# A change to a kernel

A Trainium2 kernel in Tile. Each change is traced through the code before it is run; then its result is given, and at the end why.

## The inputs

From the reference program:

~~~python
D_MODEL = 1024
BATCH = 1
SEQ = 1024
DEPTH = 1
HEAD_DIM = 64
N_HEADS = 4
BRANCH_W = N_HEADS * HEAD_DIM
N_BRANCH = 4
Q_BLOCK = 128
CMP_BLOCK = 32
SEL_BLOCK = 64
SEL_TOPK = 16
NSA_WINDOW = 512
SWA_WINDOW = 128
SWA_KV_HEADS = 2
RET_CHUNK = 128
RMS_EPS = 1e-6
LN_EPS = 1e-5
NEG_INF = -1e30
TINY = 1e-30
FORCED_SCORE = 1e4
IN_WIDTHS = (
    BRANCH_W, 6 * HEAD_DIM, 3 * N_HEADS, BRANCH_W,
    BRANCH_W, SWA_KV_HEADS * HEAD_DIM, SWA_KV_HEADS * HEAD_DIM, BRANCH_W,
    BRANCH_W, BRANCH_W, BRANCH_W, BRANCH_W,
    BRANCH_W, BRANCH_W, BRANCH_W, BRANCH_W,
)
IN_W = sum(IN_WIDTHS)
IN_OFFSETS = tuple(int(v) for v in np.cumsum(IN_WIDTHS)[:-1])
D_MIX = D_MODEL
D_CONF = D_MIX // 4
D_ATT = D_MIX // 4
D_SC = D_MIX // 4
D_POOL = D_MIX - D_CONF - D_ATT - D_SC
N_ATT_HEADS = D_ATT // HEAD_DIM
CONF_KERNEL = 31
SC_KERNEL = 3
POOL_WINDOWS = (2, 4, 8, 16)
N_POOL_GROUPS = len(POOL_WINDOWS)
POOL_GROUP_DIM = D_POOL // N_POOL_GROUPS
D_FF = 4 * D_MODEL
def setup_inputs(seed=0):
    out = dict(first_inputs(seed))
    for name, value in second_inputs(seed + 1).items():
        if name != "x":
            out[name + "_2"] = value
    return out
def setup_inputs(seed=0):
    import zlib
    import numpy as np
    out = dict(_drawn_inputs(seed))
    spreads = {}
    factors = {'b_ada': 3.53,
     'norm_g': 3.641,
     'cmp_pos': 8.0,
     'sink': 200.0,
     'b_forget_2': 8.0,
     'conf_ln_g_2': 3.643,
     'conf_ln_b_2': 21.35,
     'pool_scale_2': 2.775,
     'g_ple_pre_2': 5.764}
    for name, (base, spread) in spreads.items():
        noise = np.random.default_rng([zlib.crc32(name.encode()), seed]).standard_normal(out[name].shape)
        drawn = base * np.exp(spread * noise) if base else spread * noise
        out[name] = jnp.asarray(drawn.astype(out[name].dtype))
    for name, factor in factors.items():
        out[name] = (out[name] * factor).astype(out[name].dtype)
    return out
~~~

## The kernel

This version passes the check below. Parts that the changes do not touch are left out, as marked.

~~~python
from contextlib import ExitStack
import numpy as np
import concourse.bass as bass
import concourse.tile as tile
from concourse import mybir
from concourse._compat import with_exitstack
F32 = mybir.dt.float32
F32R = mybir.dt.float32r
AF = mybir.ActivationFunctionType
ALU = mybir.AluOpType
AX = mybir.AxisListType
PSUM = bass.MemoryType.PSUM
DRAM = bass.MemoryType.DRAM
P = 128
S = 1024
D = 1024
NT = S // P
KC = D // P
NEG = -1e30
# ... lines 20 to 26 stand in the diff
    f = np.float32
    p = np.arange(P)[:, None]
    c = {}
    rel = p + 896 - np.arange(1024)[None, :]
    c["trel"] = np.where(rel >= 0, -rel, NEG)
    rel = p + 512 - np.arange(640)[None, :]
    c["wrel"] = np.where((rel >= 0) & (rel < 512), -rel, NEG)
    rel = p + 128 - np.arange(256)[None, :]
    b = np.where((rel >= 0) & (rel < 128), -rel, NEG)
    c["brel"], c["brel2"] = b[:, :128], b[:, 128:]
    t = (np.arange(NT)[None, :, None] * P + p[:, :, None])
    dist = t - (np.arange(32)[None, None, :] * 32 + 31)
    c["crel"] = np.where(dist >= 0, -dist, NEG).reshape(P, 256)
    lg = np.log(f(1.0) - np.asarray(2.0 ** (-5.0 - np.arange(4)), f)).astype(f)
    i = np.arange(P)
    diff = (i[None, :] - i[:, None]).astype(f)
    c["dm"] = np.concatenate([np.where(diff >= 0, np.exp(lg[h] * np.maximum(diff, 0)), 0) for h in range(4)], 1)
    xi = np.exp(lg[:, None] * (i + 1)[None, :].astype(f)).astype(f)
    c["xi"] = np.concatenate([np.repeat(xi[2 * q:2 * q + 2], 64, axis=0) for q in range(2)], 1)
    zeta = np.exp(lg[:, None] * (P - 1 - i)[None, :].astype(f)).astype(f)
    c["zeta"] = np.repeat(zeta.T, 64, axis=1)
    c["ident"] = np.eye(P)
    c["causal"] = np.where(p >= np.arange(P)[None, :], 0.0, NEG)
    c["nsl"] = np.tile(-np.asarray(SLOPES), (P, 1))
    c["isl"] = np.tile(1.0 / np.asarray(SLOPES), (P, 1))
    c["valid"] = (p >= 31).astype(f)
    gch = np.exp(lg * f(P)).astype(f)
    c["gch"] = np.stack([np.repeat(gch[2 * q:2 * q + 2], 64) for q in range(2)], 1)
    w = np.stack([np.repeat(np.asarray([2, 4]), 64), np.repeat(np.asarray([8, 16]), 64)], 1)
    c["invw"] = 1.0 / w
    c["icnt"] = np.concatenate([1.0 / np.minimum(np.arange(16)[None, :] + 1, w[:, q:q + 1]) for q in range(2)], 1)
    c["neg1"] = np.full((P, 2), -1.0)
    out = []
    for names in (_C1, _C2):
        a = np.concatenate([np.asarray(c[n], f) for n, _ in names], axis=1)
        assert a.shape == (P, sum(k for _, k in names))
        out.append(np.ascontiguousarray(a, f))
    return out
@with_exitstack
def hybrid_then_mix_kernel(ctx: ExitStack, tc, I, c1, c2, out, dbg=None, upto=99):
    nc = tc.nc
    ve, ac, po, pe, sy = nc.vector, nc.scalar, nc.gpsimd, nc.tensor, nc.sync
    dbg = dbg or {}
    main = ctx.enter_context(tc.tile_pool(name="main", bufs=1))
    ps = ctx.enter_context(tc.tile_pool(name="ps", bufs=1, space=PSUM))
    dram = ctx.enter_context(tc.tile_pool(name="dram", bufs=1, space=DRAM))
    NBLK, NW = _T["NBLK"], _T["NW"]
    uid = [0, 0]
    cur = [main]
    def nm(s):
        uid[0] += 1
        return f"{s}_{uid[0]}"
    def blk(dt=F32, shape=(P, 1024)):
        return main.tile(list(shape), dt, name=nm("blk"), tag="blk", bufs=NBLK)
    def tmp(tag, n, bufs=2, dt=F32):
        return cur[0].tile([P, n], dt, name=nm(tag), tag=tag, bufs=bufs)
    def small(n, tag="sm", bufs=12):
        return main.tile([P, n], F32, name=nm(tag), tag=f"{tag}{n}", bufs=bufs)
    def bank(tag, bufs):
        return ps.tile([P, 512], F32, name=nm(tag), tag=tag, bufs=bufs)
    def mmb():
        return bank("mm", _T["MM"])
    def stb():
        return bank("s", _T["SB"])
    def trb():
        return bank("t", _T["TB"])
    def obk():
        return bank("o", _T["OB"])
# ... lines 95 to 114 left out
    def copy(dst, src, eng, scale=None):
        if eng == "a":
# ... lines 117 to 120 left out
    def sub_lo(lo, x, hi, eng="v", scale=1.0):
        if eng == "p":
            po.tensor_tensor(lo, x, hi.bitcast(F32), op=ALU.subtract)
        else:
            ve.scalar_tensor_tensor(out=lo, in0=x, scalar=scale, in1=hi.bitcast(F32), op0=ALU.mult, op1=ALU.subtract)
    def const_tile(src, names, tag):
        n = sum(k for _, k in names)
# ... lines 128 to 134 left out
    class W:
        pass
    def split_w(w, raws, per, n, tag, bufs, hieng, loeng):
        for b, raw in raws:
            hi = main.tile([P, per, n], F32R, name=nm("wh"), tag=tag, bufs=bufs or NW)
            lo = main.tile([P, per, n], F32R, name=nm("wl"), tag=tag, bufs=bufs or NW)
            with stream(_T["STW"], -20000000):
              copy(hi[:], raw[:], pick("whi", hieng or _T["WHI"]))
              sub_lo(lo[:], raw[:], hi[:], pick("wlo", loeng or (_T["WLO2"] if uid[1] else _T["WLO"])))
            w.h[b] = hi
            w.l[b] = lo
    def load_w(srcs, n, kc=KC, per=None, tag="w", bufs=None, hieng=None, loeng=None, dma=None, order=None):
# ... lines 147 to 151 left out
        for i, b in enumerate(order):
            raw = main.tile([P, per, n], F32, name=nm("wr"), tag=tag, bufs=bufs or NW)
# ... lines 154 to 156 left out
            if len(raws) == _T["SG"] or i == len(order) - 1:
# ... lines 158 to 164 left out
    class A:
        def __init__(self, nk=KC):
            self.nk = nk
            self.h = [[None] * ((nk + 1) // 2) for _ in range(2)]
            self.l = [[None] * ((nk + 1) // 2) for _ in range(2)]
# ... lines 170 to 178 left out
    def mm3(dst, items):
        n = len(items)
        for i, (sh, sl, mh, ml) in enumerate(items):
            pe.matmul(dst, sh, mh, start=(i == 0), stop=False)
            pe.matmul(dst, sh, ml, start=False, stop=False)
            last = pe.matmul(dst, sl, mh, start=False, stop=(i == n - 1))
        return last
# ... lines 186 to 189 left out
    def conv_steps(n):
        for _ in range(n):
            if convs:
                if next(convs[0], "end") == "end":
                    convs.pop(0)
                elif _T["CALT"]:
                    convs.append(convs.pop(0))
    def product_done(last):
        conv_steps(_T["CPP"])
# ... lines 199 to 203 left out
        for e in due:
            pend.remove(e)
            with tc.issue_after(last.ins):
                e[1]()
    def gemm_T(dst, w, c0, a, half, ks=None):
        return mm3(dst, [(w.hi(k, c0, c0 + P), w.lo(k, c0, c0 + P), a.hi(k, half), a.lo(k, half))
                         for k in (ks or range(a.nk))])
    def gemm_N(dst, a, t, w, c0, c1, ks=None):
# ... lines 212 to 227 left out
    for _, ap, o, n in vecs:
# ... lines 229 to 236 left out
    for name, _, _, n in vecs:
        V[name] = cols[:, o:o + n]
        o += n
    def rstd_of(dst, ss, n, eps, m=1):
        ve.tensor_scalar(dst, ss, 1.0 / n, eps, op0=ALU.mult, op1=ALU.add)
        po.tensor_tensor(dst, dst, mhalf[:, :m], op=ALU.pow)
# ... lines 243 to 249 left out
    cur[0] = start.enter_context(tc.tile_pool(name="st", bufs=1))
    x = I["x"][0]
    prev = [None]
    def load(dst, src):
        if prev[0] is None:
            d = sy.dma_start(dst, src)
        else:
            with tc.issue_after(prev[0].ins):
# ... lines 258 to 262 left out
    def proj_load(half, dma):
        pin[half] = blk(F32, (P, 4, 256))
        dma(pin[half][:], I["p_2"][0, 0].rearrange("(t p) n -> p t n", p=P)[:, half * 4:half * 4 + 4, :])
        if not wproj:
            class Q:
                dma_start = staticmethod(dma)
            wproj.append(load_w([(kview(I["w_ple_proj_2"][0]), 0)], 1024, kc=2, dma=Q, **(dict(tag="blk", bufs=NBLK) if _T["PWT"] and dma is load else {})))
    def proj(half, early=False):
# ... lines 271 to 273 left out
        pT = A(2)
# ... lines 275 to 281 left out
        for t in range(4 * half, 4 * half + 4):
            if early:
                proj_rows[t] = blk()
            for n in range(2):
# ... lines 286 to 288 left out
                if early:
                    copy(proj_rows[t][:, cs], m[:], pick("pe", _T["PSE"]), 0.5)
# ... lines 291 to 296 left out
    hT = A()
# ... lines 298 to 324 left out
    def x_mod1(half, kp, j, src):
        k = 2 * kp + j
        a_, s_ = mod[:, 16 + k:17 + k], mod[:, k:k + 1]
        dst = xT[half, kp][:, j, :]
        ac.activation(hT.hi(k, half), src, AF.Identity, scale=a_, bias=s_)
        ve.tensor_scalar(dst, src, a_, s_, op0=ALU.mult, op1=ALU.add)
        sub_lo(hT.lo(k, half), dst, hT.hi(k, half), "vp"[j])
# ... lines 332 to 342 left out
    ve.scalar_tensor_tensor(out=sc[:], in0=sc[:], scalar=1.0, in1=V["c"], op0=ALU.add, op1=ALU.mult)
# ... lines 344 to 348 left out
    def ada(c0, n, new_u, new_w, dma, side=(), new_t=None):
# ... lines 350 to 352 left out
        for k in range(KC):
# ... lines 354 to 357 left out
            if k in side:
                t = u2 if k == min(side) else new_t()
                ac.activation(t, wk, AF.Copy, scale=sc[:, k:k + 1])
                if k > min(side):
                    po.tensor_tensor(u2, u2, t, op=ALU.add)
# ... lines 363 to 370 left out
    def ada_cols(c0):
        us = ada(c0, 256, st_tile("adau", 6, [256]), st_tile("wada", _T["WB"], [4, 256]), load, _T["PEA"], st_tile("adat", 2, [256]))
        c = slice(c0 // P, c0 // P + 2)
        for m in range(2):
            for j, u in enumerate(us):
                pe.matmul(aps[:, c.start + m:c.start + m + 1], u[:, m * P:(m + 1) * P], ones[:], start=(j == 0),
                          stop=(j == len(us) - 1), skip_group_check=True)
# ... lines 378 to 381 left out
    if _T["PSX"]:
        x_load(0)
    for hf in range(_T["PS"]):
        proj_load(hf, load)
    if not _T["PSX"]:
        x_load(0)
    for c in _T["PO"]:
        if c == "x":
            x_norm(0)
        elif c in "01" and int(c) < _T["PS"]:
            proj(int(c), True)
    first_w, first_b = [], [mmb(), mmb(), stb(), stb()]
    def first_load(b):
        for q in range(2):
            w = wcols(2700 + 256 * q, order=(b,), dma=InOrder, hieng="a", loeng=_T["LW"])
# ... lines 397 to 401 left out
    for kp in range(4):
        if kp in _T["FW"]:
            first_load(_T["FW"].index(kp))
        with stream(_T["STA"], -30000000):
            ada_cols(kp * 256)
        for c in _T["PO2"].get(kp, ""):
            if c == "x":
                x_norm(0)
            elif int(c) < _T["PS"]:
                proj(int(c), True)
        with stream(_T["STA"], -30000000):
            ada_cols(1024 + kp * 256)
            x_mod(0, [kp])
            if kp == 3 and _T["XN1"]:
                if _T["XL"] == 3:
                    x_load(1)
                x_norm(1)
        if kp + 10 in _T["FW"]:
            first_load(_T["FW"].index(kp + 10))
# ... lines 421 to 427 left out
        if kp == _T["XL"] and (kp < 3 or not _T["XN1"]):
# ... lines 429 to 449 left out
    def const_group(c0, names):
        t = cur[0].tile([P, 1024], F32, name=nm("cst"), tag="cst", bufs=2)
        n = sum(k for _, k in _C1 if _ in names)
# ... lines 453 to 462 left out
    def z_half(a, w, half, evac, ms=(0, 1)):
        for m in ms:
            b = mmb()
            last = gemm_T(b[:], w, m * P, a, half)
            with stream(_T["STE"], -10000000):
                evac(b, m, half)
            product_done(last)
# ... lines 470 to 476 left out
    class Y:
# ... lines 478 to 488 left out
        def gate(self, p):
# ... lines 490 to 493 left out
            def evac(b, m, half):
# ... lines 495 to 498 left out
                po.tensor_tensor(y, y, t[:], op=ALU.mult)
# ... lines 500 to 504 left out
    def fill(n=1):
        for _ in range(n):
            if fillers:
                fillers.pop(0)()
    pre_d, pre_todo = {}, [(b, g) for b in _T["PREO"] for g in range(4)]
    def pre(n=1):
        for b_, g in pre_todo[:n]:
            wm = kview(I["w_merge"][0, b_])
            w = load_w([(wm[:, :, g * 256:(g + 1) * 256], 0)], 256)
            for half in range(2):
                for m in range(2):
                    b = mmb()
                    last = gemm_T(b[:], w, m * P, hT, half)
                    with stream(_T["STE"], -10000000):
# ... lines 519 to 523 left out
                    product_done(last)
        del pre_todo[:n]
    def branch_d():
        qT, kT = [blk(), blk()], [blk(), blk()]
        for half in range(2):
            if half:
                if not _T["XN1"]:
                    x_norm(1)
                start.close()
                cur[0] = att1.enter_context(tc.tile_pool(name="att1", bufs=1))
                if _T["AG"] == 0:
# ... lines 535 to 549 left out
        ve.tensor_scalar(g2, g2, 0.5, 0.5, op0=ALU.mult, op1=ALU.add)
        const_group(2176, ("dm", "xi", "zeta"))
        if _T["AG"] == 1:
# ... lines 553 to 559 left out
        po.memset(Rt[:], 0.0)
        Rb = [[Rt[:, 2 * p + q, :] for q in range(2)] for p in range(2)]
        for n in range(NT):
# ... lines 563 to 566 left out
            for hh in range(2):
# ... lines 568 to 571 left out
                sT = cur[0].tile([P, 256], F32, name=nm("Pm"), tag="Pm", bufs=_T["PM"])
# ... lines 573 to 575 left out
            if n:
                qx = cur[0].tile([P, 256], F32, name=nm("qx"), tag="kz", bufs=2)
                for p in range(2):
                    (po if _T["QXP"] else ve).tensor_tensor(qx[:, p * P:(p + 1) * P], qT[p][:, cs], C1["xi"][:, p * P:(p + 1) * P], op=ALU.mult)
# ... lines 580 to 611 left out
            po.tensor_tensor(rs[:], rs[:], mhalf[:, :4], op=ALU.pow)
            yt = cur[0].tile([P, 256], F32, name=nm("Pm"), tag="Pm", bufs=_T["PM"])
            for h in range(4):
                ve.tensor_scalar(yt[:, h * 64:(h + 1) * 64], ops[:, h * 64:(h + 1) * 64], mv[:, h, 0:1], rs[:, h:h + 1],
                                 op0=ALU.subtract, op1=ALU.mult)
# ... lines 617 to 621 left out
            for c in _T["FD"].get(n, ""):
                dict(g=pre, p=lambda: proj(0), P=lambda: proj(1), a=ada_gate, b=ada_gate_sum)[c]()
# ... lines 624 to 632 left out
    def k_tiles():
        kh, kl = [blk(F32R), blk(F32R)], [blk(F32R), blk(F32R)]
        for hh in range(2):
            po.memset(kl[hh][64 - hh * 64:128 - hh * 64, :].bitcast(F32), 0.0)
# ... lines 637 to 650 left out
    def scores(qs, kh, kl, i, lo, diag=None):
        n = i - lo + 1
        for c0 in range(0, n, 4):
# ... lines 654 to 658 left out
            last = diag is not None and c0 + w // P == n
            pe.matmul(b[:, :w], qs[:, qc], kl[:, ks], start=False, stop=not last)
            if last:
                pe.matmul(b[:, w - P:w], diag[0][:], diag[1][:], start=False, stop=True)
            yield b, c0 * P, w
    def pv(dst, Pm, n, lo, v, start=True, stop=True):
        for c0 in range(0, n, 4):
# ... lines 666 to 669 left out
            PT = cur[0].tile([P, 4, 2, P], F32R, name=nm("PT"), tag="PT", bufs=_T["PTB"])
            t3 = tp[:, :w * P].rearrange("p (j q) -> p j q", q=P)
            copy(PT[:, :w, 0, :], t3, pick("pt", _T["PTH"]))
# ... lines 673 to 676 left out
    def join(dst, o_):
# ... lines 678 to 683 left out
        po.tensor_tensor(dst, dst, u[:], op=ALU.add)
    def softmax_pair(i, lo, qs, kh, kl, bias, slopes, heads, sink=None, weight=None, diag=None, new=None, norm=None):
# ... lines 686 to 689 left out
        for hh in range(2):
            Pm = new() if new else cur[0].tile([P, 1024], F32, name=nm("Pm"), tag="Pm", bufs=_T["PM"])
# ... lines 692 to 715 left out
        for hh in range(2):
            copy(Ps[hh][:, :n * P], Ps[hh][:, :n * P], pick("norm", norm or _T["NORM"]), rd[:, hh:hh + 1])
# ... lines 718 to 749 left out
    def attend(y, setup, tile_of, works):
# ... lines 751 to 753 left out
        todo = dict(m=fill, g=pre, q=q, z=lambda: y.gate(len(y.h)))
        for p in range(2):
            y.pair()
            for i in range(NT):
                with stream(_T["ST1"], -1000000):
# ... lines 759 to 764 left out
    def branch_b():
# ... lines 766 to 769 left out
        kd = [(blk(F32R), blk(F32R)) for _ in range(2)]
# ... lines 771 to 780 left out
        def tile_of(p, i, qs):
# ... lines 782 to 787 left out
            for hh in range(2):
                pv(o_[:, hh * 256:(hh + 1) * 256], Ps[hh], i - lo + 1, lo, v.at(p))
            y.put(p, i, o_)
        return attend(y, lambda p: q_pair(908, p), tile_of, _T["FB"])
    def branch_a():
# ... lines 793 to 827 left out
        ve.scalar_tensor_tensor(out=h2, in0=t[:64, :64], scalar=1.0, in1=hid[0:64, :64], op0=ALU.add, op1=ALU.mult)
# ... lines 829 to 857 left out
        def tile_of(p, i, qs):
# ... lines 859 to 892 left out
            Pw = softmax_pair(i, lo, qs, [kw[0]] * 2, [kw[1]] * 2,
                               [C1["wrel"][:, (4 - (i - lo)) * P:]] * 2, nsl, hd, weight=gw(2), new=blk if _T["PWB"] else None)
            for hh in range(2):
# ... lines 896 to 898 left out
                pv(dst, Ps[hh], i + 1, 0, v.at(0), start=False, stop=False)
                pv(dst, Pw[hh], i - lo + 1, lo, v.at(1), start=False)
            y.put(p, i, o_)
        return attend(y, lambda p: q_pair(0, p), tile_of, _T["FA"])
    def branch_c():
# ... lines 904 to 920 left out
        def tile_of(p, i, ops):
# ... lines 922 to 924 left out
            for hh in range(2):
                f = cur[0].tile([P, 1024], F32, name=nm("Pm"), tag="Pm", bufs=_T["PM"])
                be = cur[0].tile([P, 1024], F32, name=nm("Pm"), tag="Pm", bufs=_T["PM"])
# ... lines 928 to 930 left out
                for tl, fv in ((f, 1.0), (be, 0.0)):
                    po.affine_select(out=tl[:, n - P:n], in_=tl[:, n - P:n], pattern=[[-1, P]], compare_op=ALU.is_gt,
# ... lines 933 to 935 left out
                (ve if hh else po).tensor_tensor(be[:, :n - 1], be[:, :n - 1], f[:, 1:n], op=ALU.mult)
                pv(o_[:, hh * 256:(hh + 1) * 256], be, i + 1, 0, v[0].at(2 * p + hh))
            y.put(p, i, o_)
        return attend(y, setup, tile_of, _T["FC"])
    acc_d = [[[dram.tile([P, 512], F32, name=f"acc{b}_{m}_{q}", tag=f"acc{b}_{m}_{q}", bufs=1) for q in range(2)]
              for m in range(KC)] for b in range(3)]
    gT = A()
    def merge(bi, y, step):
# ... lines 944 to 946 left out
        def group(g):
# ... lines 948 to 952 left out
            for half in range(2):
                for m in range(2):
# ... lines 955 to 961 left out
                    else:
                        gp = mmb()
                        gemm_T(gp[:], w, m * P, hT, half)
                        with stream(_T["STE"], -10000000):
# ... lines 966 to 968 left out
                    with stream(_T["STE"], -10000000):
                        if step == 0:
                            ve.scalar_tensor_tensor(out=acc[:], in0=t[:], scalar=1.0, in1=bp[:], op0=ALU.add, op1=ALU.mult)
                        else:
                            ve.scalar_tensor_tensor(out=t[:], in0=t[:], scalar=1.0, in1=bp[:], op0=ALU.add, op1=ALU.mult)
                            po.tensor_tensor(acc[:], t[:], acc[:], op=ALU.add)
# ... lines 975 to 982 left out
            fillers.append(lambda g=g: group(g))
    gate = main.tile([P, 8, 12], F32, name="agate", tag="agate", bufs=1)
    yd = branch_d()
    if _T["AG"] == 2:
        ada_gate()
    if "b" not in str(_T["FD"]):
        ada_gate_sum()
    for pq in range(2):
        for hf in range(2):
            dump(f"yd_{pq}_{hf}", yd.hi(pq, hf).bitcast(F32))
    if upto <= 1:
        return
    merge(3, yd, 0)
    ya = branch_a()
    fill(4)
    for pq in range(2):
        for hf in range(2):
            dump(f"ya_{pq}_{hf}", ya.hi(pq, hf).bitcast(F32))
    if upto <= 3:
        return
    merge(0, ya, 1)
    yc = branch_c()
    fill(4)
    for pq in range(2):
        for hf in range(2):
            dump(f"yc_{pq}_{hf}", yc.hi(pq, hf).bitcast(F32))
    merge(2, yc, 2)
    yb = branch_b()
    fill(4)
    merge(1, yb, 3)
    fill(4)
    for k in range(8):
        for hf in range(2):
            dump(f"mg_{k}_{hf}", gT.hi(k, hf).bitcast(F32))
    if upto <= 4:
        return
    att1.close()
# ... lines 1020 to 1031 stand in the diff
            for kp in (2 * g, 2 * g + 1):
                src = tp[:, (kp - 2 * g) * 256:(kp - 2 * g) * 256 + 256].rearrange("p (k t) -> p k t", k=2)
                copy(dst.h[half][kp][:, :, o:o + P], src, "a")
                sub_lo(dst.l[half][kp][:, :, o:o + P], src, dst.h[half][kp][:, :, o:o + P], "v")
    def ot(n=1024, bufs=3, tag="ot"):
        return cur[0].tile([P, n], F32, name=nm(tag), tag=f"{tag}{n}", bufs=bufs)
    def pre_norm(src, gb, scr):
        ss = small(1)
        sumsq(ss[:], src, scr)
        r = small(1)
        rstd_of(r[:], ss[:], D, 1e-6)
        ve.scalar_tensor_tensor(out=scr, in0=src, scalar=r[:, 0:1], in1=gb, op0=ALU.mult, op1=ALU.mult)
        return scr
    def half_w(w_ap, n, in_blk, order=None):
        return load_w([(w_ap[:, :, n * 512:(n + 1) * 512], 0)], 512, order=order, **(dict(tag="blk", bufs=NBLK) if in_blk else {}))
    def out_phase(a, w, evac0, finish, ks=None, early=()):
        for t in range(NT):
            for n in range(t in early, 2):
                m = mmb()
                last = gemm_N(m[:], a, t, w[n], 0, 512, ks)
                evac0(t, n, m)
                product_done(last)
            finish(t)
    hT2 = A()
    xt, xns = {}, {}
    ph = ctx.enter_context(ExitStack())
    cur[0] = ph.enter_context(tc.tile_pool(name="out1", bufs=1))
    ssq = [cur[0].tile([P, 2], F32, name=f"ssq{t}", tag=f"ssq{t}", bufs=1) for t in range(NT)]
    row = {}
    def bcast(ap):
        t = ot(1024, 3, "gb")
        ac.dma_start(t[:], ap)
        return t
    gb = bcast(gate_d[:])
    fg = bcast(I["final_g"].rearrange("(o n) -> o n", o=1).to_broadcast([P, 1024]))
    gp = bcast(I["g_mix_pre_2"].to_broadcast([P, 1024]))
    def evac_out1(t, n, m):
        cs = slice(n * 512, (n + 1) * 512)
# ... lines 1070 to 1075 left out
        po.tensor_tensor(r, xt[t][:, cs], r, op=ALU.add)
        sumsq(ssq[t][:, n:n + 1], r, xt[t][:, cs])
    def finish_out1(t):
# ... lines 1079 to 1082 left out
        X = row[t]
        ve.scalar_tensor_tensor(out=X[:], in0=X[:], scalar=r[:, 0:1], in1=fg[:], op0=ALU.mult, op1=ALU.mult)
# ... lines 1085 to 1087 left out
        xn = pre_norm(X[:], gp[:], ot(1024, 2, "xn")[:])
        later(3, lambda: to_T(hT2, t, xn))
# ... lines 1090 to 1092 left out
    mix = A()
# ... lines 1094 to 1133 left out
    us, accs = [], [blk(), blk()]
    def conv(m, half):
        for l in range(31):
            tap(accs[m], us[m], l, dwc[:, m, 30 - l:31 - l], l == 0, half * 512, half * 512 + 512)
            yield
    first, conf_evac = [], []
    for m in range(2):
        u, w, evac = conf_group(m)
        us.append(u)
# ... lines 1143 to 1148 left out
    ph.close()
    if upto <= 5:
        return
    ph = ctx.enter_context(ExitStack())
    cur[0] = ph.enter_context(tc.tile_pool(name="att2", bufs=1))
# ... lines 1154 to 1169 left out
    ve.scalar_tensor_tensor(out=fe[:], in0=f2, scalar=-1.0, in1=f2, op0=ALU.mult, op1=ALU.min)
    ac.activation(fe[:], fe[:], AF.Exp)
    ac.activation(fe[:], fe[:], AF.Ln, bias=1.0)
    ve.scalar_tensor_tensor(out=f2, in0=f2, scalar=0.0, in1=fe[:], op0=ALU.min, op1=ALU.subtract)
    cF, lf, on = [cur[0].tile([4, 1024], F32, name=nm("Pm"), tag="Pm", bufs=_T["PM"]) for _ in range(3)]
    po.memset(on[:], 1.0)
# ... lines 1176 to 1180 left out
    ve.tensor_tensor_scan(out=cF[:], data0=on[:], data1=lf[:], initial=0.0, op0=ALU.mult, op1=ALU.add)
# ... lines 1182 to 1192 left out
    def attention(p):
# ... lines 1194 to 1196 left out
        for i in range(NT):
            with stream(_T["ST2"], -100000):
                o_ = obk()
                Ps = softmax_pair(i, 0, qs, kh, kl, bias, C2["neg1"], [1.0, 1.0], diag=(identR, causR),
                                  norm=_T["NORM2"], new=blk if 8 * p + i >= _T["PB"] else None)
                for hh in range(2):
                    pv(o_[:, hh * 256:(hh + 1) * 256], Ps[hh], i + 1, 0, vF.at(2 * p + hh))
                join(y32[2 + p][:, i * P:(i + 1) * P], o_)
            yield
    def conf_rest():
        wp = W()
        raw = main.tile([P, 2, 256], F32, name=nm("wr"), tag="w", bufs=NW)
        hi, lo = [cur[0].tile([P, 2, 256], F32R, name=nm("wp"), tag="wp", bufs=2) for _ in range(2)]
# ... lines 1210 to 1214 left out
        sa = A(2)
        for half in range(2):
            sa.alloc(half, 0)
            vv = blk(F32, (P, 2, 512))
            for q in range(4):
# ... lines 1220 to 1229 left out
                po.tensor_tensor(r[:], r[:], mhalf[:, :1], op=ALU.pow)
                xc = tmp("xc", 256)
                ve.tensor_scalar(xc[:], tp[:, :256], mv[:, 0:1], r[:, 0:1], op0=ALU.subtract, op1=ALU.mult)
# ... lines 1233 to 1239 left out
            for m in range(2):
# ... lines 1241 to 1244 left out
                sub_lo(sa.lo(m, half), vv[:, m, :], sa.hi(m, half), _T["CLO"])
# ... lines 1246 to 1253 left out
    def split_mix(k, halves=(0, 1)):
        for half in halves:
# ... lines 1256 to 1258 left out
            sub_lo(mix.lo(k, half), y32[k][:, cs], mix.hi(k, half), "pv"[half])
# ... lines 1260 to 1275 left out
    def pooling():
        bd = cur[0].tile([P, 2, P], F32, name="bd", tag="bd", bufs=1)
        po.memset(bd[:], 0.0)
# ... lines 1279 to 1281 left out
        gs = [blk(), blk()]
        z_group(hT2, wcols2(2052), lambda b, m, half: copy(gs[m][:, half * 512:(half + 1) * 512], b[:], "a"))
        for m in range(2):
            g = gs[m]
            s0, s1 = g, blk()
            steps = (1, 2) if m == 0 else (1, 2, 4, 8)
            def shift_add(eng, dst, src, l, r=slice(0, P)):
                eng.tensor_tensor(dst[r, l:], src[r, :S - l], src[r, l:], op=ALU.add)
                copy(dst[r, :l], src[r, :l], "v")
            s2 = blk()
            shift_add(po, s1, g, 1)
            if m == 0:
                lo_, hi_ = slice(0, 64), slice(64, 128)
                shift_add(po, s2, s1, 2, hi_)
                ve.tensor_copy(s2[lo_, :], s1[lo_, :])
                fin, fre = s2, s1
            else:
                lo_, hi_ = slice(0, 64), slice(64, 128)
                shift_add(po, s2, s1, 2)
                shift_add(po, s1, s2, 4)
                shift_add(po, s2, s1, 8, hi_)
                ve.tensor_copy(s2[lo_, :], s1[lo_, :])
                fin, fre = s2, s1
            ve.scalar_tensor_tensor(out=fre[:, 16:], in0=fin[:, 16:], scalar=C2["invw"][:, m:m + 1], in1=g[:, 16:],
                                    op0=ALU.mult, op1=ALU.subtract)
# ... lines 1307 to 1332 left out
    steps = dict(A=attention(0), B=attention(1), c=conf_rest(), e=out_early())
    works = dict(g=load_gains, s0=lambda: short_conv(0), s1=lambda: short_conv(1), t=lambda: conv_steps(140), q=second_qk, p=pooling)
# ... lines 1335 to 1341 left out
    w_half, ks_o = [None, None], [2 * b + j for b in _T["KS"] for j in range(2)]
# ... lines 1343 to 1345 left out
    def out_weights():
        w_half[0] = half_w(w_o, 0, False, _T["KS"])
    works["w"] = out_weights
    for n in _T["WORK"].split():
        for _ in range(int(n[1:]) if n[0] in "ABce" and n[1:] else 1):
            works[n[0] if n[0] in steps else n]()
        conv_steps(_T["CS"] if n[0] in "A" else 0)
    for k in range(8):
        for hf in range(2):
            dump(f"{('conf', 'att', 'sc', 'pool')[k // 2]}_{k % 2}_{hf}", mix.hi(k, hf).bitcast(F32))
    ph.close()
    uid[1] = 0
    if upto <= 6:
        return
    hn = A()
    mlp = ctx.enter_context(ExitStack())
    keep = mlp.enter_context(tc.tile_pool(name="keep", bufs=1))
    ph = ctx.enter_context(ExitStack())
    cur[0] = ph.enter_context(tc.tile_pool(name="out2", bufs=1))
# ... lines 1365 to 1375 left out
    def finish_out2(t):
# ... lines 1377 to 1380 left out
        X = xt[t]
# ... lines 1382 to 1386 left out
        xn = pre_norm(X[:], gpre[:], ot(1024, 2, "xn")[:])
        xns[t] = xn
        if t < NT - 2:
            sy.dma_start(xn_d[t][:], xn)
        if t < 4:
            later(3, lambda: to_T(hn, t, xn))
    out_phase(mix, [w_half[0] or half_w(w_o, 0, False, _T["KS"]), half_w(w_o, 1, True, _T["KS"])], evac_out2, finish_out2,
# ... lines 1394 to 1396 left out
    mlp_o = {i: [dram.tile([P, 2, 512], F32, name=f"s{i}_{q}", tag=f"s{i}_{q}", bufs=1) for q in range(NG // 2)]
             for i in ("a11", "a12", "a22", "s1", "s2", "s3", "s4")}
    def chunks(hi, lo):
        return lambda k: (hi[k // 2][:, k % 2, :], lo[k // 2][:, k % 2, :])
    def product(dst, w, x, first):
        for k in range(4):
# ... lines 1403 to 1405 left out
            last = pe.matmul(dst, wl, xh, start=False, stop=k == 3, skip_group_check=True)
        return last
    def t_pair(t):
        o = t * P
        if t + 4 < NT - 2:
            xb = main.tile([P, 1024], F32, name=nm("wr"), tag="w", bufs=NW)
# ... lines 1412 to 1417 left out
        k1, k2 = slice(0, 512), slice(512, 1024)
        ve.tensor_tensor(d[:, k1], xb[:, k1], xa[:, k1], op=ALU.subtract)
        ve.tensor_tensor(e[:, k1], xb[:, k2], d[:, k1], op=ALU.subtract)
        ve.tensor_tensor(d[:, k2], xb[:, k2], xb[:, k1], op=ALU.subtract)
        ve.tensor_tensor(e[:, k2], xa[:, k2], e[:, k1], op=ALU.subtract)
        for name, src in (("t1", d[:, k1]), ("b22", xb[:, k2]), ("t2", e[:, k1]), ("t3", d[:, k2]), ("t4", e[:, k2])):
            if name not in parts:
                parts[name] = [[blk(F32R, (P, 2, 512)) for _ in range(2)] for _ in range(2)]
            hi, lo = parts[name]
            tp = trb()
            for q in range(4):
                transpose(tp[:, q * P:(q + 1) * P], src[:, q * P:(q + 1) * P], ident)
            for kp in range(2):
                s3 = tp[:, kp * 256:kp * 256 + 256].rearrange("p (k t) -> p k t", k=2)
                copy(hi[kp][:, :, o:o + P], s3, "a")
                sub_lo(lo[kp][:, :, o:o + P], s3, hi[kp][:, :, o:o + P], "v")
            yield
    parts = {}
    def right(name):
        if name in ("b11", "b21"):
            k0 = 4 * (name == "b21")
            return lambda k: (hn.hi(k0 + k, 0), hn.lo(k0 + k, 0))
        return chunks(*parts[name])
    def up_p1(pa, a, wa):
        last = product(a[:], lambda k: wa(k), right("b11"), True)
        copy(pa[:, 0], a[:], "a")
        product_done(last)
    def relu2(x):
        ac.activation(x, x, AF.Square)
    def up_p2(pa, a, wa):
        last = product(a[:], lambda k: wa(4 + k), right("b21"), False)
        ac.activation(pa[:, 1], a[:], AF.Relu)
        relu2(pa[:, 1])
        product_done(last)
    def up_tile():
        return keep.tile([P, 2, 512], F32, name=nm("pa"), tag="pa", bufs=4)
    units = (u for t in range(4) for u in t_pair(t))
# ... lines 1455 to 1460 stand in the diff
        up_p1(pa, a, wa)
        sy.dma_start(p1_d[g][:], pa[:, 0])
        next(units, None)
        up_p2(pa, a, wa)
# ... lines 1465 to 1476 stand in the diff
        return main.tile([P] + list(shape), dt, name=nm("wh"), tag="w", bufs=NW)
    def us_tile():
        return cur[0].tile([P, 512], F32, name=nm("us"), tag="us", bufs=6)
    def up_group(g, hook):
        rf = cur[0].tile([P, 8, 256], F32, name=nm("wu"), tag="wu", bufs=2)
        for fh in range(2):
            c0 = fh * 2048 + g * P
            sy.dma_start(rf[:, :, fh * P:(fh + 1) * P], w_up[:, :, c0:c0 + P])
        a11, a12, a21, a22 = rf[:, :4, :P], rf[:, 4:, :P], rf[:, :4, P:], rf[:, 4:, P:]
        f23, f14 = wslot((2, 4, P), F32), wslot((2, 4, P), F32)
        ve.tensor_tensor(f14[:, 0], a21, a22, op=ALU.add)
        ve.tensor_tensor(f23[:, 0], f14[:, 0], a11, op=ALU.subtract)
        ve.tensor_tensor(f23[:, 1], a11, a21, op=ALU.subtract)
        ve.tensor_tensor(f14[:, 1], a12, f23[:, 0], op=ALU.subtract)
        led = g in LED
        pa = up_tile()
        if led:
            sy.dma_start(pa[:, 0], p1_d[g][:])
            sy.dma_start(pa[:, 1], mlp_o["a11"][g // 2][:, g % 2, :])
        else:
            ha, la = wslot((8, P)), wslot((8, P))
            copy(ha[:], rf[:, :, :P], "a")
            sub_lo(la[:], rf[:, :, :P], ha[:])
            wa = lambda k: (ha[:, k], la[:, k])
            a = mmb()
            up_p1(pa, a, wa)
        h23, s23 = wslot((2, 4, P)), wslot((2, 4, P))
        copy(h23[:], f23[:], "a")
        sub_lo(s23[:], f23[:], h23[:])
        h14, s14 = wslot((2, 4, P)), wslot((2, 4, P))
        b, c = stb(), trb()
        ub = blk(F32, (P, 2, 512))
        def p6():
            last = product(b[:], lambda k: (h23[:, 0, k], s23[:, 0, k]), right("t2"), True)
            with tc.issue_after(ve.tensor_tensor(ub[:, 0], b[:], pa[:, 0], op=ALU.add).ins):
                hook()
            product_done(last)
        def p7():
            last = product(b[:], lambda k: (h23[:, 1, k], s23[:, 1, k]), right("t3"), False)
            ve.tensor_tensor(ub[:, 1], b[:], pa[:, 0], op=ALU.add)
            product_done(last)
        def p5():
            copy(h14[:], f14[:], "a")
            sub_lo(s14[:], f14[:], h14[:])
            last = product(c[:], lambda k: (h14[:, 0, k], s14[:, 0, k]), right("t1"), True)
            if led:
                q5 = us_tile()
                copy(q5[:], c[:], "a")
            else:
                ve.tensor_tensor(ub[:, 1], c[:], ub[:, 1], op=ALU.add)
            product_done(last)
            return q5 if led else None
        def p4():
            h22 = wslot((2, 4, P))
            copy(h22[:, 0], a22, "a")
            sub_lo(h22[:, 1], a22, h22[:, 0])
            last = product(b[:], lambda k: (h22[:, 0, k], h22[:, 1, k]), right("t4"), False)
            ve.tensor_tensor(pa[:, 0], b[:], pa[:, 0], op=ALU.add)
            product_done(last)
        def p3():
            last = product(c[:], lambda k: (h14[:, 1, k], s14[:, 1, k]), right("b22"), False)
            ve.tensor_tensor(ub[:, 0], c[:], ub[:, 0], op=ALU.add)
            product_done(last)
        p6()
        if led:
            q5 = p5()
            p7()
            ve.tensor_tensor(ub[:, 1], q5[:], ub[:, 1], op=ALU.add)
            p3()
            p4()
        else:
            up_p2(pa, a, wa)
            sy.dma_start(mlp_o["a11"][g // 2][:, g % 2, :], pa[:, 1])
            p7()
            p5()
            p4()
            p3()
        for x_ in (ub[:, 1], pa[:, 0], ub[:, 0]):
# ... lines 1555 to 1564 stand in the diff
    raws, left = {}, {}
    def load_raws(stage, fh, nh):
        for q in range(4):
            t = blk(F32, (P, 2, 512))
            k0 = fh * 16 + stage * 8 + 2 * q
            sy.dma_start(t[:], w_down[:, k0:k0 + 2, nh * 512:(nh + 1) * 512])
            raws[stage, fh, nh, q] = t
    def load_left(stage, name, q):
        if (stage, name, q) not in left:
            left[stage, name, q] = blk(F32, (P, 2, 512))
            sy.dma_start(left[stage, name, q][:], mlp_o[name][stage * 4 + q][:])
        return left.pop((stage, name, q)) if q is not None else None
    def first_left(name):
        for q in range(4):
            t = load_left(0, name, q)
            left[0, name, q] = t
    led, rest = list(LED), list(range(LED[0]))
    seq = []
    while rest:
        seq.append(rest.pop(0))
        if len(led) > 3:
            seq.append(led.pop(0))
    seq += led
    hooks = {led[0]: lambda: load_raws(0, 0, 0), led[1]: lambda: load_raws(0, 0, 1),
             led[2]: lambda: (first_left("a11"), load_raws(0, 1, 1), first_left("s2"), load_raws(0, 1, 0))}
    for g in seq:
        up_group(g, hooks.get(g, lambda: None))
    ph.close()
    mlp.close()
    ph = ctx.enter_context(ExitStack())
    cur[0] = ph.enter_context(tc.tile_pool(name="mlp", bufs=1))
    def ple_weights(n):
        src, w = kview(I["w_ple_gate_2"][0])[:, :, n * 512:(n + 1) * 512], W()
        w.h, w.l = {}, {}
        for b in range(4):
            raw = blk(F32, (P, 2, 512))
            sy.dma_start(raw[:], src[:, 2 * b:2 * b + 2, :])
            w.h[b], w.l[b] = [blk(F32R, (P, 2, 512)) if n else wslot((2, 512)) for _ in range(2)]
            copy(w.h[b][:], raw[:], "a")
            sub_lo(w.l[b][:], raw[:], w.h[b][:])
        w.hi = lambda k, c0, c1: w.h[k // 2][:, k % 2, c0:c1]
        w.lo = lambda k, c0, c1: w.l[k // 2][:, k % 2, c0:c1]
        return w
    def bcast2(ap):
        t = blk()
        ac.dma_start(t[:], ap)
        return t
    acc = [ot(1024, 8, "acc") for _ in range(NT)]
    hg = A()
    gains = {}
    def finish_mlp(t):
        if not gains:
            gains["post"] = bcast2(I["g_mlp_post_2"].to_broadcast([P, 1024]))
            gains["pre"] = bcast2(I["g_ple_pre_2"].to_broadcast([P, 1024]))
        X = blk()
        sy.dma_start(X[:], h2_d[t][:])
        ss = small(1)
        sumsq(ss[:], acc[t][:], ot(1024, 1, "scr")[:])
        r = small(1)
        rstd_of(r[:], ss[:], D, 1e-6)
        ve.scalar_tensor_tensor(out=acc[t][:], in0=acc[t][:], scalar=r[:, 0:1], in1=gains["post"][:], op0=ALU.mult, op1=ALU.mult)
        ve.tensor_tensor(acc[t][:], acc[t][:], X[:], op=ALU.add)
        if "h3" in dbg:
            sy.dma_start(dbg["h3"][t * P:(t + 1) * P, :], acc[t][:])
        return pre_norm(acc[t][:], gains["pre"][:], X[:])
    n1, n2 = slice(0, 512), slice(512, 1024)
    order = (("a11", "b11"), ("s2", "t2"), ("s3", "t3"), ("a22", "t4"), ("s1", "t1"), ("s4", "b22"), ("a12", "b21"))
    def add(dst, a, b, op=ALU.add):
        ve.tensor_tensor(dst, a, b, op=op)
    def evac_down(stage, i, b, j):
        lo_, hi_ = acc[j], acc[j + 4]
        c11, c12, c21, c22 = lo_[:, n1], lo_[:, n2], hi_[:, n1], hi_[:, n2]
        if stage == 0:
            if i == 0:
                copy(c11, b, "a")
            elif i == 1:
                add(c12, b, c11)
            elif i == 2:
                add(c22, b, c12)
            elif i == 3:
                add(c21, b, c22)
            elif i == 4:
                add(c22, b, c22)
                add(c12, b, c12)
            elif i == 5:
                add(c12, b, c12)
            else:
                add(c11, b, c11)
            return
        if i == 0:
            run[j] = cur[0].tile([P, 512], F32, name=nm("run"), tag="run", bufs=4)
            copy(run[j][:], b, "a")
            add(c11, b, c11)
        elif i == 1:
            add(run[j][:], b, run[j][:])
            add(c12, run[j][:], c12)
        elif i == 2:
            add(run[j][:], b, run[j][:])
            add(c22, run[j][:], c22)
            add(c21, run[j][:], c21)
        elif i == 3:
            add(c21, b, c21)
        elif i == 4:
            add(c22, b, c22)
            add(c12, b, c12)
        elif i == 5:
# ... lines 1671 to 1692 stand in the diff
                    ts["t4", q] = ts["t2", q]
                T = {"b11": b11, "b22": b22, "b21": b21}.get(tn) or ts[tn, q]
                S_ = load_left(stage, sn, q)
                sh, sl, th, tl = (wslot((2, 512)) for _ in range(4))
                copy(sh[:], S_[:], "a")
                copy(th[:], T[:], "a")
                sub_lo(sl[:], S_[:], sh[:])
                sub_lo(tl[:], T[:], th[:])
                for c in range(2):
                    first, stop = q == 0 and c == 0, q == 3 and c == 1
                    for j in range(4):
                        ts_ = slice(j * P, (j + 1) * P)
                        d = banks[j][:]
# ... lines 1706 to 1713 stand in the diff
            if stage == 1 and i == 4:
                for t in range(4, 8):
                    xn4[t] = finish_mlp(t)
    w_ple[0] = ple_weights(0)
    for t in range(4):
        xn = finish_mlp(t)
        later(4 + 2 * t, lambda t=t, xn=xn: to_T(hg, t, xn))
    lpost = bcast2(I["g_ple_post_2"].to_broadcast([P, 1024]))
    ssq = [cur[0].tile([P, 3], F32, name=f"sst{t}", tag=f"sst{t}", bufs=1) for t in range(NT)]
    last_t = 3
    row, xt = {}, {}
    pieces = lambda t: [(0, 512), (512, 768), (768, 1024)] if t == last_t else [(0, 512), (512, 1024)]
    def evac_ple(t, j, c0, c1, m):
        cs = slice(c0, c1)
        if t not in row:
            row[t] = blk()
            xt[t] = blk()
            sy.dma_start(xt[t][:], proj_d[t][:])
        r = row[t][:, cs]
        e = xt[t][:, cs]
        ac.activation(r, m, AF.Tanh, scale=0.5)
        ve.scalar_tensor_tensor(out=r, in0=r, scalar=1.0, in1=e, op0=ALU.add, op1=ALU.mult)
        sumsq(ssq[t][:, j:j + 1], r, e)
        (po if _T["PLP"][j] == "p" else ve).tensor_tensor(r, r, lpost[:, cs], op=ALU.mult)
    def finish_ple(t):
        n = len(pieces(t))
        s_ = small(1)
        ve.tensor_tensor(s_[:], ssq[t][:, 0:1], ssq[t][:, 1:2], op=ALU.add)
        if n == 3:
            ve.tensor_tensor(s_[:], s_[:], ssq[t][:, 2:3], op=ALU.add)
        r = small(1)
        rstd_of(r[:], s_[:], D, 1e-6)
        for c0 in (0, 512):
            cs = slice(c0, c0 + 512)
            rw = row[t][:, cs]
            ve.scalar_tensor_tensor(out=rw, in0=rw, scalar=r[:, 0:1], in1=acc[t][:, cs], op0=ALU.mult, op1=ALU.add)
            sy.dma_start(out[t * P:(t + 1) * P, cs], rw)
# ... lines 1751 to 1753 left out
    for t, j in todo:
        c0, c1 = pieces(t)[j]
        m = mmb()
        last = gemm_N(m[:, :c1 - c0], hg, t, w_ple[c0 // 512], c0 % 512, c0 % 512 + c1 - c0)
        evac_ple(t, j, c0, c1, m[:, :c1 - c0])
        product_done(last)
# ... lines 1760 to 1762 left out
    ph.close()
# ... lines 1764 to 1782 left out
~~~

## The check

Each version is built for the chip and then run in the instruction-level simulator with its race detector on. The run must end, and the outputs must be finite and agree with the reference within bounds. A version can fail by a data race, a semaphore race, a deadlock, NaN or inf, wrong values, a read of memory that it has not written, or a refusal by the build. The simulator fills memory that was never written with NaN and refuses most reads of bytes that still belong to an earlier tile. Tile gives a tile its slot at its first write; tiles of one tag take their slots in the order in which the code first writes them, while other ready work may be reordered; a deadlock over slots is found when the kernel is built.

## Change 1, to the kernel above

~~~diff
--- before.py
+++ after.py
@@ -20,7 +20,7 @@
 LOW = -3e38
 SLOPES = [2.0 ** -2, 2.0 ** -4, 2.0 ** -6, 2.0 ** -8]
 QS = 0.125
-_T = dict(STA='s', XN1=0, PWT=1, PO='0x1', PO2={}, PS=2, PSX=0, PSE='a', PB=99, PEA=(0, 1, 4), WB=8, XL=3, CLO='p', STE=None, STW=None, ST1='b', ST2='b', PLP='pvv', WLO2='p', QXP=1, LW='vp', LEAD=8, FD={0: 'g', 1: 'b', 6: 'g'}, FW=(0, 2), AG=0, PREO=(0, 2, 1), PMB=0, PWB=1, PM=3, SG=2, FA={(0, 2): 'g', (0, 3): 'mmm', (0, 7): 'qm', (1, 0): 'gg', (1, 6): 'gz'}, FB={(0, 3): 'm', (0, 7): 'qm', (1, 3): 'm', (1, 5): 'z', (1, 7): 'm'}, FC={(0, 3): 'mm', (0, 7): 'q', (1, 3): 'zm', (1, 6): 'm'}, NORM='v', NORM2='v', CS=8, MM=2, SB=2, TB=3, OB=1, WHI='aaav', WLO='pv', PTH='a', NW=9, NBLK=31, PTB=2, XN=1, AS=(2, 4, 6, 7), CPP=2, CALT=1, WORK='s0 A A A A A A A A s1 q t B c B B c c B p w B 5 6b c c c 4 0a 1a g 6a 7 3a 2 e e c c c B e B c B 1b e 0b 3b', KS=(2, 0, 3, 1))
+_T = dict(STA='s', XN1=0, PWT=1, PO='0x1', PO2={}, PS=2, PSX=0, PSE='a', PB=99, PEA=(0, 1, 4), WB=8, XL=3, CLO='p', STE=None, STW=None, ST1='b', ST2='b', PLP='pvv', WLO2='p', QXP=1, LW='vp', LEAD=10, FD={0: 'g', 1: 'b', 6: 'g'}, FW=(0, 2), AG=0, PREO=(0, 2, 1), PMB=0, PWB=1, PM=3, SG=2, FA={(0, 2): 'g', (0, 3): 'mmm', (0, 7): 'qm', (1, 0): 'gg', (1, 6): 'gz'}, FB={(0, 3): 'm', (0, 7): 'qm', (1, 3): 'm', (1, 5): 'z', (1, 7): 'm'}, FC={(0, 3): 'mm', (0, 7): 'q', (1, 3): 'zm', (1, 6): 'm'}, NORM='v', NORM2='v', CS=8, MM=2, SB=2, TB=3, OB=1, WHI='aaav', WLO='pv', PTH='a', NW=9, NBLK=31, PTB=2, XN=1, AS=(2, 4, 6, 7), CPP=2, CALT=1, WORK='s0 A A A A A A A A s1 q t B c B B c c B p w B 5 6b c c c 4 0a 1a g 6a 7 3a 2 e e c c c B e B c B 1b e 0b 3b', KS=(2, 0, 3, 1))
 _C1 = [("trel", 1024), ("wrel", 640), ("crel", 256), ("brel", 128), ("brel2", 128), ("dm", 512), ("xi", 256), ("zeta", 256)]
 _C2 = [("ident", 128), ("causal", 128), ("nsl", 4), ("isl", 4), ("valid", 1), ("gch", 2), ("invw", 2), ("icnt", 32), ("neg1", 2)]
 def _shape_constants():
@@ -1020,12 +1020,12 @@
     xn_d = [dram.tile([P, 1024], F32, name=f"xn_{t}", tag=f"xn_{t}", bufs=1) for t in range(NT)]
     x2_d = [dram.tile([P, 1024], F32, name=f"x2_{t}", tag=f"x2_{t}", bufs=1) for t in range(NT)]
     h2_d = [dram.tile([P, 1024], F32, name=f"h2_{t}", tag=f"h2_{t}", bufs=1) for t in range(NT)]
-    def to_T(dst, t, xn):
+    def to_T(dst, t, xn, gs=(0, 1)):
         half, o = t // 4, (t % 4) * P
         if t % 4 == 0:
             for kp in range(4):
                 dst.alloc(half, kp)
-        for g in range(2):
+        for g in gs:
             tp = trb()
             for q in range(4):
                 transpose(tp[:, q * P:(q + 1) * P], xn[:, (4 * g + q) * P:(4 * g + q + 1) * P], ident)
@@ -1455,6 +1455,10 @@
     LED = range(NG - _T["LEAD"], NG)
     p1_d = {g: dram.tile([P, 512], F32, name=f"p1_{g}", tag=f"p1_{g}", bufs=1) for g in LED}
     for g in LED:
+        if g == LED[-2]:
+            for _ in units:
+                pass
+            ph.close()
         w = load_w([(w_up[:, :, g * P:(g + 1) * P], 0)], P)
         pa, a = up_tile(), mmb()
         wa = lambda k, w=w: (w.hi(k, 0, P), w.lo(k, 0, P))
@@ -1465,12 +1469,7 @@
         sy.dma_start(mlp_o["a11"][g // 2][:, g % 2, :], pa[:, 1])
         for _ in range(2):
             next(units, None)
-    for _ in units:
-        pass
     assert not pend
-    ph.close()
-    if upto <= 7:
-        return
     ph = ctx.enter_context(ExitStack())
     cur[0] = ph.enter_context(tc.tile_pool(name="up", bufs=1))
     def wslot(shape, dt=F32R):
@@ -1555,10 +1554,11 @@
             ac.activation(x_, x_, AF.Relu)
             relu2(x_)
         us = [us_tile() for _ in range(3)]
-        po.tensor_tensor(us[0][:], ub[:, 0], ub[:, 1], op=ALU.add)
-        po.tensor_tensor(us[1][:], us[0][:], pa[:, 1], op=ALU.subtract)
-        po.tensor_tensor(us[2][:], pa[:, 0], us[1][:], op=ALU.subtract)
-        po.tensor_tensor(ub[:, 0], pa[:, 1], ub[:, 0], op=ALU.subtract)
+        eng = ve if g == seq[-1] else po
+        eng.tensor_tensor(us[0][:], ub[:, 0], ub[:, 1], op=ALU.add)
+        eng.tensor_tensor(us[1][:], us[0][:], pa[:, 1], op=ALU.subtract)
+        eng.tensor_tensor(us[2][:], pa[:, 0], us[1][:], op=ALU.subtract)
+        eng.tensor_tensor(ub[:, 0], pa[:, 1], ub[:, 0], op=ALU.subtract)
         for name, src in (("a22", ub[:, 1]), ("s1", us[0][:]), ("s2", us[1][:]), ("a12", pa[:, 0]),
                           ("s4", us[2][:]), ("s3", ub[:, 0])):
             sy.dma_start(mlp_o[name][g // 2][:, g % 2, :], src)
@@ -1671,22 +1671,23 @@
             add(c12, b, c12)
         else:
             add(c11, b, c11)
-    run, xn4 = {}, {}
+    run, xn4, behind = {}, {}, {}
     for stage in range(2):
         ts = {}
         for i, (sn, tn) in enumerate(order):
             if stage == 0 and i >= 3:
                 load_raws(1, *((0, 0), (0, 1), (1, 1), (1, 0))[i - 3])
-            if stage == 1 and i == 6:
+            if stage == 1 and i == 4:
                 w_ple = [None, ple_weights(1)]
             banks = [mmb(), mmb(), stb(), stb()] if i % 2 == 0 else [trb(), trb(), trb(), obk()]
             for q in range(4):
                 b11, b12, b22, b21 = (raws[(stage,) + k + (q,)] for k in ((0, 0), (0, 1), (1, 1), (1, 0)))
                 if i == 1:
                     t1, t2 = blk(F32, (P, 2, 512)), blk(F32, (P, 2, 512))
-                    add(t1[:], b12[:], b11[:], ALU.subtract)
-                    add(t2[:], b22[:], t1[:], ALU.subtract)
-                    add(b12[:], b22[:], b12[:], ALU.subtract)
+                    with tc.issue_after(behind[q].ins):
+                        add(t1[:], b12[:], b11[:], ALU.subtract)
+                        add(t2[:], b22[:], t1[:], ALU.subtract)
+                        add(b12[:], b22[:], b12[:], ALU.subtract)
                     ts["t1", q], ts["t2", q], ts["t3", q] = t1, t2, b12
                 elif i == 3:
                     add(ts["t2", q][:], b21[:], ts["t2", q][:], ALU.subtract)
@@ -1706,8 +1707,10 @@
                         pe.matmul(d, sh[:, c, ts_], th[:, c, :], start=first, stop=False)
                         pe.matmul(d, sh[:, c, ts_], tl[:, c, :], start=False, stop=False)
                         last = pe.matmul(d, sl[:, c, ts_], th[:, c, :], start=False, stop=stop)
-                if xn4 and i == 6:
-                    to_T(hg, 4 + q, xn4[4 + q])
+                    if xn4 and i == 6:
+                        with tc.issue_after(last.ins):
+                            to_T(hg, 4 + q, xn4[4 + q], (c,))
+                behind[q] = last
             for j in range(4):
                 evac_down(stage, i, banks[j][:], j)
             product_done(last)
~~~

### Trace

**Step 1. Hunks in order.**
- `_T`: `LEAD` goes from 8 to 10. This sets `LED`, the `p1_d` tiles, `seq` and the groups that carry `hooks`.
- `to_T` gains `gs`, the set of four-chunk transposes to run; it touches `trb` banks and `dst.alloc`.
- LED loop: at `g == LED[-2]` the remaining `units` are drained and `ph` (pool "out2") closes. The later drain, close and `upto <= 7` return go.
- `up_group` tail: four subtract/add ops run on `ve` for `seq[-1]`, on `po` otherwise.
- Down phase: `behind[q]` is new; `ple_weights(1)` moves from i 6 to i 4; the i == 1 adds sit in `issue_after`; `to_T(hg, ...)` is called per `c` with `(c,)`.

**Step 2. What is NG?** Its line is left out. `c0 = fh * 2048 + g * P` makes 2048 / 128 = 16 groups per half, and `mlp_o[name][stage * 4 + q]` reaches index 7 of `range(NG // 2)`. So NG = 16. `LED` was 8..15 and is now 6..15. `hooks` and `up_group` both take `LED` from the same name, and `p1_d` is keyed over it, so group 6 and 7 loads have a written source.

**Step 3. `seq` by hand.** `led` = 6..15 (10), `rest` = 0..5 (6).
Trips: 0,6 / 1,7 / 2,8 / 3,9 / 4,10 / 5,11. At the last trip `len(led)` is 5, so the pop happens and 4 remain.
`led` = [12, 13, 14, 15], and `seq` ends 5, 11, 12, 13, 14, 15.
Earlier: `led` = 8..15 with eight rests; five pops left [13, 14, 15].
The hooks sit on `led[0]`, `led[1]`, `led[2]`. Before: 13, 14, 15, so the large third hook ran in the last group. Now: 12, 13, 14, and group 15 comes after the third hook. Does group 15 still find room?

**Step 4. Tiles of tag "blk", 31 slots.**
- `parts`: five names, each `[[blk(...) for _ in range(2)] for _ in range(2)]`, 4 tiles, so 20. Every `up_group` reads all five (t2, t3, t1, t4, b22), so they live into group 15.
- Hook on 12: `load_raws(0, 0, 0)`, 4 tiles. Hook on 13: `load_raws(0, 0, 1)`, 4 tiles. Both are read first in the down phase.
- Hook on 14: `first_left("a11")` 4, `load_raws(0, 1, 1)` 4, `first_left("s2")` 4, `load_raws(0, 1, 0)` 4: 16 tiles, also first read in the down phase.
- `ub = blk(...)`: one per group, first written by `ve.tensor_tensor(ub[:, 0], b[:], pa[:, 0], ...)` in `p6`.
Where `hn` lives is not printed.

**Step 5. The order of first writes.** In the code: ub12, 4 raws, ub13, 4 raws, ub14, 16 tiles, ub15. The hook runs inside group 14's `p6`, right after ub14's write. Slots are given in that order, so ub15 gets one only after all 16 of the third hook.
With 20 parts and 8 raws held, 3 slots remain once ub14 is stored and released. The 16 need 13 more, which can come only from `parts`.

**Step 6. Can the parts be released without ub15?** Reordering of ready work is allowed, so the most generous schedule is taken for group 15 (led branch).
- `p6` matmuls write PSUM `b` and read t2; no blk is needed. t2 frees 4.
- `p5` writes `c`, evacuated by `copy(q5[:], c[:], "a")` into a `us` tile. t1 frees 4.
- `p3` writes `c` after the q5 copy. Its matmuls could go ahead of `p7` if the scheduler chooses. b22 frees 4.
- `p7` writes `b` again. That must follow the read of `b` by the `ub[:, 0]` add in `p6`, which is ub15's first write. So t3 stays.
- `p4` writes `b` after `p7`. So t4 stays.
Held at least: t3 and t4 8, earlier raws 8, third hook 16, which is 32 against 31, before ub15 is even counted. The 16th tile waits for t3 or t4; those wait for `p7`/`p4`; those wait for the `ub[:, 0]` add; that add waits behind the 16th tile. The cycle closes on any schedule.

**Step 7. Is the count fair to the passing code?** There, the third hook ran in group 15 after ub15's write. At that write the live tiles were at most 20 + 8 + ub14 + ub15 = 30, within 31. Afterwards `p7`, `p4` and the rest need no new blk, so all 20 parts drain and the 16 loads follow. The count agrees with `NBLK=31`, and it is the shift by one group that breaks it. Does `issue_after` in `p6` move the loads later? Its edge goes from an instruction on `ve`, while the loads are on `sy`; it does not change the order of first writes.

**Step 8. Early `ph.close()`.** The last two LED trips use `load_w` ("w" in `main`), `up_tile` (`keep`), `mmb` and `units` already empty: `next(units, None)` returns None. Nothing printed takes a tile from the closed pool.

**Step 9. Engine switch.** `ub`, `us` and `pa` are SBUF fp32, legal for `ve`. `seq` is a closure name set before the first call to `up_group`. Fine.

**Step 10. Down phase.** `behind[q]` is set at i = 0 for each q before i = 1 reads it, and its matmul precedes the adds. At i = 4 of stage 1 the early `ple_weights(1)` competes with t1, b22 and b21 (12 blk); 12 more fit.
In `to_T(hg, 4, xn, (0,))` and then `(1,)`, `t % 4 == 0` holds both times, so `alloc` is called twice for half 1. If `alloc` makes fresh tiles, chunks 0 to 3 of t = 4 would land in abandoned tiles and the new ones would hold unwritten columns. The body of `alloc` is left out, so this stays open.

**Step 11. Weighing.** The slot cycle of steps 5 and 6 is certain and is met while the kernel is built, before any simulation could reach the double `alloc`. The forecast is a deadlock over the "blk" slots at group 15.

Verdict before the run: it deadlocks (chance of passing: 5 in 100).

### Result

The version deadlocked.

~~~text
DeadlockException: Deadlock detected!
Tile s_3271_17447 (needed by I-17465, InstMatmult from kernel.py::1707) is waiting for a slot of tag 's' of pool 'ps' (bufs=2); all of that tag's slots are held by s_3252_17337, s_3270_17446.
Tile wh_3277_17481 (needed by I-17486, InstTensorScalarPtr from kernel.py::125) is waiting for a slot of tag 'w' of pool 'main' (bufs=9); all of that tag's slots are held by wh_3248_17331, wh_3249_17332, wh_3256_17396, wh_3272_17448, wh_3273_17449, wh_3274_17450, wh_3275_17451, wh_3276_17480, wh_3278_17482.
Tile blk_3254_17339 (needed by I-17352, InstTensorTensor from kernel.py::1510) is waiting for a slot of tag 'blk' of pool 'main' (bufs=31); all of that tag's slots are held by blk_2893_14915, blk_2894_14916, blk_2895_14917, blk_2896_14918, blk_2898_14943, blk_2899_14944, blk_2900_14945, blk_2901_14946, blk_3183_16969, blk_3184_16971, blk_3185_16973, blk_3186_16975, blk_3203_17089, blk_3204_17091, blk_3205_17093, blk_3206_17095, blk_3224_17211, blk_3225_17213, blk_3226_17215, blk_3227_17217, blk_3228_17219, blk_3229_17221, blk_3230_17223, blk_3231_17225, blk_3232_17227, blk_3233_17229, blk_3234 [cut]
If the tiles on a line above must be live at the same time, raise bufs= for their tag or give some of them another tag.
  line 1782, in kernel: with tile.TileContext(nc, schedule_with_timeline_sim=True) as tc:
~~~

## Trying a fix

Steps 5 and 6 found this: blk_3254, group 15's ub needed at line 1510, waits on 31 "blk" slots; the message's list is cut. The three hooks must sit on the last three groups. Step 10's likely double alloc is mended too: only the call holding g 0 allocates.

~~~diff
--- before.py
+++ after.py
@@ -1023,5 +1023,5 @@
     def to_T(dst, t, xn, gs=(0, 1)):
         half, o = t // 4, (t % 4) * P
-        if t % 4 == 0:
+        if t % 4 == 0 and 0 in gs:
             for kp in range(4):
                 dst.alloc(half, kp)
@@ -1586,6 +1586,6 @@
             seq.append(led.pop(0))
     seq += led
-    hooks = {led[0]: lambda: load_raws(0, 0, 0), led[1]: lambda: load_raws(0, 0, 1),
-             led[2]: lambda: (first_left("a11"), load_raws(0, 1, 1), first_left("s2"), load_raws(0, 1, 0))}
+    hooks = {seq[-3]: lambda: load_raws(0, 0, 0), seq[-2]: lambda: load_raws(0, 0, 1),
+             seq[-1]: lambda: (first_left("a11"), load_raws(0, 1, 1), first_left("s2"), load_raws(0, 1, 0))}
     for g in seq:
         up_group(g, hooks.get(g, lambda: None))
~~~

The hooks move to 13, 14 and 15, so the 16 tiles follow ub15's first write: 20 parts, 8 raws, ub14 and ub15 make at most 30 of 31, and no later product of group 15 takes a blk. Half 1 of hg is allocated once, before both chunk groups. The remaining risk is the down phase, where ple_weights(1) now comes earlier; 12 tiles beside t1, b22 and b21 give 24, and the gains and X tiles bring at most 30. It should pass. Chance of passing: 86 in 100.

The patched version passed the check.

The run confirms the repair in the simulator; the patched version was not run on a chip. It cures the fault and adds no dependency. It gives up issuing each hook's loads one group earlier. "The three hooks must sit on the last three groups" is too strong: the first two may stay on 12 and 13, as long as the third does not fill the slots ahead of `ub` of 15. "At most 30" omits `load_left`'s tiles. The `0 in gs` hunk guesses at left-out `alloc`; no run tested it alone.

## Why change 1 failed

The case turns on the rule that a slot is given at a tile's first write, in code order within a tag; it comes from the check's text. All but one of the third hook's tiles stay held for the down phase. Beside t3, t4 and the eight raws they leave no slot for a `ub` that is first written after them. Before the change, `LEAD=8` left exactly three entries in `led`, and `led[2]` was therefore the last group.

On a chip. The build stops while the instructions are being ordered, so no program exists and nothing reaches a chip.

The trace in hindsight. The forecast of the deadlock was right. Steps 3 to 6 decided it: four leftover led groups, then too few slots for the third hook's tiles and `ub`. Steps 5 and 6 are false in one point: slots come not only from `parts`, because the down phase could read and free the first a11 tile before group 15 ended, so the hook held 15 tiles and not 16. With t3, t4 and the eight raws that makes 31. The message bears out step 6 on `parts`: two early runs of four are still held, fitting t3 and t4, so the other 12 had been freed. It prints group 15's `ub` as the waiter, while step 6 put the wait at the hook's sixteenth tile; since first writes of a tag go in code order, all sixteen had been given slots by then. Step 10's doubt about the second `alloc` rested on a left-out body. The patched version guards that call as well, so its pass does not settle whether the doubt was founded.

To carry over. When a change alters how many entries a scheduling loop leaves in a list, recompute which iteration each index such as `led[0]` or `led[2]` names. Then count the slots of the tag that the hooked loads hold while a later iteration must still first-write a tile of that tag.
